# A change to a kernel

A Trainium2 kernel in raw Bass. Each change is traced through the code before it is run; then its result is given, and at the end why.

## The inputs

From the reference program:

~~~python
D_MODEL = 1024
BATCH = 1
SEQ = 1024
DEPTH = 1
DEC_BATCH = 8
DEC_SEQ = 1
PAST_LEN = 1024
PAGE_SIZE = 128
HEAD_DIM = 64
H_FOX = 6
H_SB = 6
FOX_W = H_FOX * HEAD_DIM
SB_W = H_SB * HEAD_DIM
D_LRU = D_MODEL - FOX_W - SB_W
LRU_BLOCKS = 4
LRU_BW = D_LRU // LRU_BLOCKS
LRU_C = 8.0
LRU_CONV = 4
D_FF = 2816
FFN_CONV = 3
Q_BLOCK = 128
DN_ALPHA = (2 * DEPTH) ** 0.25
DN_BETA = (8 * DEPTH) ** -0.25
LN_EPS = 1e-5
FGATE_BIAS = 3.0
IN_SIZES = (FOX_W, FOX_W, FOX_W, H_FOX, SB_W, SB_W, SB_W, D_LRU, D_LRU)
IN_SCALES = (1.0, 1.0, DN_BETA, 1.0, 1.0, 1.0, DN_BETA, 1.0, 1.0)
IN_SPLITS = tuple(int(v) for v in np.cumsum(IN_SIZES)[:-1])
kernel_name = "hybrid_fox_sb_rglru_step"
~~~

The reference program's inputs, by name, type and shape:

~~~text
x_prompt: float32 [1, 1024, 1024]
x_sample: float32 [8, 1, 1024]
cache_fox_k: float32 [1, 80, 128, 6, 64]
cache_fox_v: float32 [1, 80, 128, 6, 64]
cache_fox_logf: float32 [1, 80, 128, 6]
cache_sb_k: float32 [1, 80, 128, 6, 64]
cache_sb_v: float32 [1, 80, 128, 6, 64]
state_lru_h: float32 [1, 8, 256]
state_lru_conv: float32 [1, 8, 3, 256]
state_ffn_conv: float32 [1, 8, 2, 2816]
page_table: int32 [8, 8]
c_prompt: float32 [1, 1024]
c_sample: float32 [8, 1024]
w_ada: float32 [1, 1024, 6144]
b_ada: float32 [1, 6144]
w_in: float32 [1, 1024, 2822]
b_fgate: float32 [1, 6]
w_lru_conv: float32 [1, 4, 256]
b_lru_conv: float32 [1, 256]
w_rgate: float32 [1, 4, 64, 64]
b_rgate: float32 [1, 256]
w_igate: float32 [1, 4, 64, 64]
b_igate: float32 [1, 256]
lru_lambda: float32 [1, 256]
w_out: float32 [1, 1024, 1024]
ln1_g: float32 [1, 1024]
ln1_b: float32 [1, 1024]
w_up: float32 [1, 1024, 5632]
w_ffn_conv: float32 [1, 3, 2816]
b_ffn_conv: float32 [1, 2816]
w_down: float32 [1, 2816, 1024]
ln2_g: float32 [1, 1024]
ln2_b: float32 [1, 1024]
~~~

## The kernel

This version passes the check below. Parts that the changes do not touch are left out, as marked.

~~~python
import concourse.bass as bass
from concourse import mybir
from concourse.alu_op_type import AluOpType as ALU
from contextlib import ExitStack
F32 = mybir.dt.float32
F32R = mybir.dt.float32r
I32 = mybir.dt.int32
ACT = mybir.ActivationFunctionType
AX = mybir.AxisListType
ds = bass.ds
P = 128
def hybrid_step(nc, i, o):
    SEQ, D = i["x_prompt"].shape[1:]
    NB = i["x_sample"].shape[0]
    TOK = SEQ + NB
    NCH = 3
    CH = TOK // NCH
    KT = D // P
    TT = SEQ // P
    HD = i["cache_fox_k"].shape[4]
    H = i["cache_fox_k"].shape[3]
    W = H * HD
    WT = W // P
    DL = i["state_lru_h"].shape[2]
    LT = DL // P
    DFF = i["w_down"].shape[1]
    FT = DFF // P
    NPG = i["page_table"].shape[1]
    NPOOL = i["cache_fox_k"].shape[1]
    NC = NB + 1
    FQ, FK, FV, FG = 0, W, 2 * W, 3 * W
    SQ = FG + H
    SK, SV, XR = SQ + W, SQ + 2 * W, SQ + 3 * W
    XG = XR + DL
# ... lines 35 to 37 left out
    with ExitStack() as ctx:
        def sb(name, shape, dt=F32):
            return ctx.enter_context(nc.sbuf_tensor(name, shape, dt))
        def sem(name):
            return ctx.enter_context(nc.semaphore(name))
        def sems(name, n):
            return [sem(f"{name}{k}") for k in range(n)]
        qk_scr = nc.dram_tensor("qk_scr", [2, 2 * W, SEQ], F32).ap()
        f_scr = nc.dram_tensor("f_scr", [4, H, SEQ], F32).ap()
        sq_scr = nc.dram_tensor("sq_scr", [NB, 2 * W], F32).ap()
        psA = ctx.enter_context(nc.psum_tensor("psA", [P, 3, 512], F32))
        psB = ctx.enter_context(nc.psum_tensor("psB", [P, 3, 512], F32))
        psT = ctx.enter_context(nc.psum_tensor("psT", [P, 2, 512], F32))
        proj_ps = (psA, psB)
        ident = sb("ident", [P, P])
        acts_hi = sb("acts_hi", [P, KT, TOK], F32R)
        acts_lo = sb("acts_lo", [P, KT, TOK], F32R)
        modT = sb("modT", [P, 6 * KT, NC])
        NVA = 6 * KT + 4 * LT + 4 * LT + 2 * KT
        NVB = 4 * FT
        NVC = NB * 3 * LT + NB * LT
        NVD = NB * 2 * FT
# ... lines 60 to 64 left out
        misc = sb("misc", [P, TOK])
# ... lines 66 to 70 left out
        def sbA(name, shape, dt=F32):
            return stA.enter_context(nc.sbuf_tensor(name, shape, dt))
# ... lines 73 to 85 left out
        A_ADA = 0
        A_WLC = 6 * KT
        A_BLC = A_WLC + 4 * LT
        A_BR = A_BLC + LT
        A_BI = A_BR + LT
        A_LAM = A_BI + LT
        A_L1G = A_LAM + LT
        A_L1B = A_L1G + KT
        A_WFC = NVA
        A_BFC = NVA + 3 * FT
        A_SLC = NVA + NVB
        A_SLH = A_SLC + NB * 3 * LT
        A_SFC = NVA + NVB + NVC
        st = ExitStack()
        def sb1(name, shape, dt=F32):
            return st.enter_context(nc.sbuf_tensor(name, shape, dt))
# ... lines 102 to 111 left out
        def sb2(name, shape, dt=F32):
            return st2.enter_context(nc.sbuf_tensor(name, shape, dt))
# ... lines 114 to 118 left out
        def sb3(name, shape, dt=F32):
            return st3.enter_context(nc.sbuf_tensor(name, shape, dt))
# ... lines 121 to 128 left out
        def sb4(name, shape, dt=F32):
            return st4.enter_context(nc.sbuf_tensor(name, shape, dt))
        k_st = sb4("k_st", [P, 2, SEQ], F32R)
        v_raw = sb4("v_raw", [P, 2, TT, HD])
        v_st = sb4("v_st", [P, 2, TT, 2 * HD], F32R)
        o_low = misc[:, 0:512]
        o_sum = misc[:, 512:1024]
        st5 = ExitStack()
        def sb5(name, shape, dt=F32):
            return st5.enter_context(nc.sbuf_tensor(name, shape, dt))
        fq_rows = sb5("fq_rows", [P, 2, SEQ], F32R)
        fk_rows = sb5("fk_rows", [P, 2, SEQ], F32R)
        probs = sb5("probs", [P, 3, SEQ])
        pt_hi = sb5("pt_hi", [P, 2, TT, P], F32R)
        pt_lo = sb5("pt_lo", [P, 2, TT, P], F32R)
        row_max = sb5("row_max", [P, 16])
        row_sum = sb5("row_sum", [P, 16])
        row_inv = sb5("row_inv", [P, 16])
        st5.close()
        st6 = ExitStack()
        def sb6(name, shape, dt=F32):
            return st6.enter_context(nc.sbuf_tensor(name, shape, dt))
# ... lines 151 to 159 left out
        def sb7(name, shape, dt=F32):
            return st7.enter_context(nc.sbuf_tensor(name, shape, dt))
# ... lines 162 to 194 left out
        def sb8(name, shape, dt=F32):
            return st8.enter_context(nc.sbuf_tensor(name, shape, dt))
# ... lines 197 to 203 left out
        GMAX = 6
        GROUPS = []
# ... lines 206 to 209 left out
        def sb9(name, shape, dt=F32):
            return st9.enter_context(nc.sbuf_tensor(name, shape, dt))
# ... lines 212 to 220 left out
        def sbB(name, shape, dt=F32):
            return stB.enter_context(nc.sbuf_tensor(name, shape, dt))
# ... lines 223 to 327 left out
        f_t = sem("f_t")
        f_h = sem("f_h")
        f_l = sem("f_l")
        f_o = sem("f_o")
        o_c = sem("o_c")
        o_x = sem("o_x")
        o_h = sem("o_h")
        o_l = sem("o_l")
        b_z = sem("b_z")
        b_c = sem("b_c")
        b_m = sem("b_m")
        b_e = sem("b_e")
        b_l = sem("b_l")
# ... lines 341 to 348 left out
        k_raw = w_raw[:, 2:4].rearrange("p a k n -> p a (k n)")
        q_hi = w_hi[:].rearrange("p a k n -> p a (k n)")
        q_lo = w_lo[:].rearrange("p a k n -> p a (k n)")
        F_STEPS = 2 * TT
        F_USES = [(s, b) for s in range(F_STEPS) for b in range(1 if s % TT < 4 else 2)]
        F_N = len(F_USES)
        def f_cum(s):
            return sum(1 for x, _ in F_USES if x <= s)
        B_ONE = [(c, kb, max(0, kb * P - 512 * c)) for c in range(2) for kb in range(4 * c + 3, -1, -1)]
        B_STEPS = [(par,) + x for x in B_ONE for par in range(2)]
        B_N = len(B_STEPS)
        B_LAST = [max(k for k, x in enumerate(B_STEPS) if x[0] == g % 2 and x[1] == g // 2) for g in range(4)]
        assert B_N % 4 == 0 and TT == 8
        SCALE = HD ** -0.5
        BIG = 40.0
        LN_EXP = "natural_log_exp_and_others"
        R_CONV = 7 * LT + 1
        R_LOGA = R_CONV + 4 + LT
        R_ONE = R_LOGA + 3
        R_COLS = R_ONE + 2 + LT + 2 + 1
        R_ROWS = R_COLS + 4
        D_SELF, D_MAX, D_MIN = 4, 8, 10
        D_FOX, D_SB, D_P = D_MIN + 3, D_MIN + 6, D_MIN + 7
        D_ACC = D_P + 1
        D_LAST = D_ACC + 4
        def y_bank(tt):
            return (psT[:, 0:2], psB[:, 1:3])[tt % 2]
        V_BANKS = [psA[:, 0], psA[:, 1], psA[:, 2], psB[:, 0], psB[:, 1], psB[:, 2], psT[:, 0], psT[:, 1]]
        def z_bank(k):
            return (psA[:, 0], psB[:, 0], psT[:, 0])[k % 3]
        block = ctx.enter_context(nc.Block())
        FG_N = 6 * WT
        ADA1 = 2 * KT * P // 512
        ADA2 = 4 * KT * P // 512
        ADA_IN = ADA2 - 2 * WT
        NSMALL = 16
        pools = (i["cache_fox_k"][0].rearrange("n t h d -> n t (h d)"),
                 i["cache_sb_k"][0].rearrange("n t h d -> n t (h d)"))
        ALPHA = 2.0 ** 0.25
        EPS = 1e-5
        NF = [sum(GROUPS[:k]) for k in range(len(GROUPS) + 1)]
# ... lines 390 to 399 left out
        def v_pages(engine, b, kind):
            for p in range(NPG):
                page = engine.value_load(table[0:1, ds(b * NPG + p, 1)], min_val=0, max_val=NPOOL - 1)
                engine.wait_ge(d_v, 2 * NPG * b + NPG * kind + p + 1)
                engine.dma_start(v_page[:, kind, p], vpools[kind][ds(page, 1)].rearrange("a t w -> (a t) w")).then_inc(s_vl[NPG * kind + p], 16)
        @block.sync
        def _(sp):
            small = 0
            def load(dst, src):
                nonlocal small
                small += 16
                sp.dma_start(dst, src).then_inc(s_small, 16)
# ... lines 412 to 437 left out
            def ada_load(n, slot):
                sp.wait_ge(s_amm, n - 1)
                sp.dma_start(w_ada1[:, slot], w_ada[:, :, ds(n * 512, 512)]).then_inc(s_al[slot], 16)
            def w_load(n, slot, col):
                sp.wait_ge(s_wlo, n + 1)
                sp.dma_start(w_raw[:, slot], w_in[:, :, ds(col, P)]).then_inc(s_wl[slot], 16)
# ... lines 444 to 449 left out
            def pages(u, b, kind):
                sp.wait_ge(s_km, 8 * u + 8)
                sp.dma_start(q_row[:, kind], sq_scr[ds(b, 1), kind * W:kind * W + W].to_broadcast([P, W])).then_inc(s_ql[kind], 16)
                for p in range(NPG):
                    page = sp.value_load(table[0:1, ds(b * NPG + p, 1)], min_val=0, max_val=NPOOL - 1)
                    sp.wait_ge(s_kfree, 8 * u + p + 1)
                    if kind == 0:
                        sp.dma_start(lf_pages[:, p, ds(b, 1), :].rearrange("p a h -> p (a h)"),
                                     i["cache_fox_logf"][0][ds(page, 1)].rearrange("a t h -> (a t) h")).then_inc(s_lf, 16)
                    sp.dma_start(k_page[:, p], pools[kind][ds(page, 1)].rearrange("a t w -> (a t) w")).then_inc(s_kl[p], 16)
            def q_tile(t, columns):
                for j in range(2):
                    w_load(2 * t + j + 2, j, columns[j])
                    ada_load(ADA1 + ADA_IN + 2 * t + j, j)
# ... lines 464 to 468 left out
            def kv_tile(t, columns):
                for j in range(4):
                    if columns[j] is None:
                        sp.wait_ge(s_wlo, FG_N + 1)
                        sp.dma_start(w_raw[:, 0, :, 0:H], w_in[:, :, FG:FG + H]).then_inc(s_wl[0], 16)
                    else:
                        w_load(2 * WT + 4 * t + j + 2, j % 2, columns[j])
                    if j == 0:
                        sp.wait_ge(s_sq, 16)
                    pages(4 * t + j, 2 * t + j // 2, j % 2)
# ... lines 479 to 494 left out
            def qkv_load(fox, t, par):
                hd = 2 * t + par
                row = hd * HD + (0 if fox else W)
                for half in range(2):
                    sp.dma_start(q_raw[half * HD:half * HD + HD, par], qk_scr[0, ds(row, HD)]).then_inc(s_hl[par], 16)
                    sp.dma_start(k_raw[half * HD:half * HD + HD, par], qk_scr[1, ds(row, HD)]).then_inc(s_hl[par], 16)
                v = o["p_fox_v" if fox else "p_sb_v"][0, 0].rearrange("(t p) h d -> p t h d", p=P)
                sp.dma_start(v_raw[:, par], v[:, :, ds(hd, 1)].rearrange("p t a d -> p t (a d)")).then_inc(s_hl[par], 16)
            def f_load(t, par):
                hd = 2 * t + par
                sp.dma_start(fq_rows[0:2, par].bitcast(F32), f_scr[0:2, ds(hd, 1)].rearrange("n a s -> n (a s)")).then_inc(s_fl[par], 16)
                sp.dma_start(fk_rows[2:4, par].bitcast(F32), f_scr[2:4, ds(hd, 1)].rearrange("n a s -> n (a s)")).then_inc(s_fl[par], 16)
# ... lines 507 to 539 left out
            def g_load(m, slot, src, nk=KT):
                sp.wait_ge(g_ws, m + 1)
                sp.dma_start(w_raw[:, slot, 0:nk], src).then_inc(g_wl[slot], 16)
# ... lines 543 to 595 left out
        def _(pool):
# ... lines 597 to 612 left out
            def unit(u, kind, round_):
                for p in range(NPG):
                    if p == 0:
                        pool.wait_ge(s_ql[kind], 16 * round_)
                    pool.wait_ge(s_kl[p], 16 * (u + 1))
                    last = nc.gpsimd.tensor_tensor(k_page[:, p], k_page[:, p], q_row[:, kind], ALU.mult)
                    last.then_inc(s_km, 1)
# ... lines 620 to 633 left out
            with pool.Fori(0, WT) as t:
                for x in range(B_N):
                    par, c, kb, q0 = B_STEPS[x]
                    pool.wait_ge(b_h, B_N * t + x + 1)
                    nc.gpsimd.tensor_tensor(w_lo2[:, x % 2, q0:512], z_w[:, x % 4, q0:512], w_hi2[:, x % 2, q0:512].bitcast(F32),
                                            ALU.subtract).then_inc(b_lo, 1)
            with pool.Fori(0, NB) as b:
                v_pages(pool, b, 1)
            for n in range(2 * KT):
                f, cols = n % KT, slice(n // KT * 512, n // KT * 512 + 512)
                pool.wait_ge(n_hi, n + 1)
                nc.gpsimd.tensor_tensor(acts_lo[:, f, cols], h2_full[:, n % 2], acts_hi[:, f, cols].bitcast(F32), ALU.subtract).then_inc(n_lo, 1)
            pool.wait_ge(y_b, 48)
            for tt in range(TT + 1):
# ... lines 648 to 651 left out
        def _(dve):
# ... lines 653 to 664 left out
            dve.wait_ge(s_vte, 3)
            def mod_evict(n, chunk, bank):
                dve.wait_ge(s_atr, n + 1)
                nc.vector.tensor_tensor(modT[:, ds(4 * chunk, 4)], bank.rearrange("p (k c) -> p k c", c=NC),
                                        vecT[:, ds(4 * chunk, 4)].rearrange("p (k c) -> p k c", c=1).to_broadcast([P, 4, NC]),
                                        ALU.add).then_inc(s_aev, 1)
# ... lines 671 to 674 left out
            def split(n, half, round_, cols=P):
                dve.wait_ge(s_wl[half], 16 * round_)
                dve.wait_ge(s_pm, n + 1)
                nc.vector.tensor_copy(w_hi[:, half, :, 0:cols], w_raw[:, half, :, 0:cols]).then_inc(s_whi, 1)
                dve.wait_ge(s_whi, n + 1)
                nc.vector.tensor_tensor(w_lo[:, half, :, 0:cols], w_raw[:, half, :, 0:cols], w_hi[:, half, :, 0:cols].bitcast(F32),
                                        ALU.subtract).then_inc(s_wlo, 1)
            split(0, 0, 1)
            for h in range(2):
                for f in range(KT):
                    n = h * KT + f
                    dve.wait_ge(s_hf, n + 1)
                    nc.vector.tensor_copy(acts_hi[:, f, h * 512:h * 512 + 512], h_full[:, n % 2]).then_inc(s_hhi, 1)
                    dve.wait_ge(s_hhi, n + 1)
                    nc.vector.tensor_tensor(acts_lo[:, f, h * 512:h * 512 + 512], h_full[:, n % 2],
                                            acts_hi[:, f, h * 512:h * 512 + 512].bitcast(F32), ALU.subtract).then_inc(s_hlo, 1)
            dve.wait_ge(s_vt, 3)
            dve.wait_ge(s_one, 1)
# ... lines 693 to 695 left out
            dve.wait_ge(s_hs, 2)
            nc.vector.tensor_copy(acts_hi[:, :, SEQ:TOK], hs_full[:]).then_inc(s_hs, 1)
            dve.wait_ge(s_hs, 3)
            nc.vector.tensor_tensor(acts_lo[:, :, SEQ:TOK], hs_full[:], acts_hi[:, :, SEQ:TOK].bitcast(F32), ALU.subtract).then_inc(s_hs, 1)
            for n in range(ADA1, ADA1 + ADA_IN - 1):
                mod_evict(n, n, psT[:, 1, 0:4 * NC])
            def reduce(u, kind, b):
                for p in range(NPG):
                    dve.wait_ge(s_km, 8 * u + p + 1 + 2 * NPG)
                    nc.vector.tensor_reduce(scores[:, kind, p, ds(b, 1), :].rearrange("p a h -> p (a h)"),
                                            k_page[:, p].rearrange("p (h d) -> p h d", d=HD),
                                            AX.X, ALU.add).then_inc(s_kfree, 1)
# ... lines 708 to 717 left out
            V = nc.vector
            def step(ins):
                ins.then_inc(s_fc, 1)
            def gates_logit():
                dve.wait_ge(s_const, 2)
                V.tensor_copy(ident_r[:], ident[:])
                V.tensor_copy(mask_r[:], mask_f[:]).then_inc(s_cr, 1)
                dve.wait_ge(s_c, 48)
                dve.wait_ge(s_pe, FG_N + 3)
                step(V.tensor_scalar(fg_y[:], fgT, bfg[:, 0:1], -1.0, ALU.add, ALU.mult))
                dve.wait_ge(s_fc, 1)
                step(V.tensor_scalar(fg_e[:], fg_y[:], BIG, None, ALU.min))
            def gates_log():
                dve.wait_ge(s_fa, 2)
                step(V.tensor_tensor(fg_e[:], fg_e[:], fg_y[:], ALU.max))
                dve.wait_ge(s_fc, 3)
                step(V.tensor_scalar(lgT[:], fg_e[:], -1.0, None, ALU.mult))
            def gates_sum():
                dve.wait_ge(s_fc, 4)
                step(V.tensor_tensor_scan(fcum[:], ones[0:H].to_broadcast([H, SEQ]), lgT[:, 0:SEQ], 0.0, ALU.mult, ALU.add))
                dve.wait_ge(s_fc, 5)
                step(V.tensor_copy(fparts[:, 0], fcum[:]))
                dve.wait_ge(s_fc, 6)
                step(V.tensor_tensor(fparts[:, 1], fcum[:], fparts[:, 0].bitcast(F32), ALU.subtract))
                step(V.tensor_scalar(fparts[:, 2], fparts[:, 0].bitcast(F32), -1.0, None, ALU.mult))
                dve.wait_ge(s_fc, 7)
                step(V.tensor_scalar(fparts[:, 3], fparts[:, 1].bitcast(F32), -1.0, None, ALU.mult))
# ... lines 745 to 763 left out
            def build_qk(m, par):
                dve.wait_ge(s_hl[par], 16 * 5 * (m + 1))
                V.tensor_scalar(q_hi[:, par], q_raw[:, par], SCALE, None, ALU.mult)
                V.tensor_copy(k_st[:, par], k_raw[:, par]).then_inc(s_bh[par], 1)
                dve.wait_ge(s_bh[par], 2 * m + 1)
                V.scalar_tensor_tensor(out=q_lo[:, par], in0=q_raw[:, par], scalar=SCALE, in1=q_hi[:, par].bitcast(F32),
                                       op0=ALU.mult, op1=ALU.subtract)
                V.tensor_tensor(k_st[HD:P, par], k_raw[HD:P, par], k_st[HD:P, par].bitcast(F32), ALU.subtract)
            def build_v(m, par):
                V.tensor_copy(v_st[:, par, :, 0:HD], v_raw[:, par]).then_inc(s_bh[par], 1)
                dve.wait_ge(s_bh[par], 2 * m + 2)
                V.tensor_tensor(v_st[:, par, :, HD:2 * HD], v_raw[:, par], v_st[:, par, :, 0:HD].bitcast(F32), ALU.subtract).then_inc(s_b, 1)
            def build(m, par):
                build_qk(m, par)
                build_v(m, par)
            def out_bank(g, n, par, tile, q0, bank):
                r = slice(par * HD, par * HD + HD)
                dve.wait_ge(o_c, n + 1)
                V.tensor_tensor(o_sum[r], bank[0:HD], o_low[r], ALU.add).then_inc(o_x, 1)
                dve.wait_ge(o_x, n + 1)
                V.tensor_copy(acts_hi[r, ds(tile, 1), q0:q0 + 512].rearrange("p a n -> p (a n)"), o_sum[r]).then_inc(o_h, 1)
                dve.wait_ge(o_h, n + 1)
                V.tensor_tensor(acts_lo[r, ds(tile, 1), q0:q0 + 512].rearrange("p a n -> p (a n)"), o_sum[r],
                                acts_hi[r, ds(tile, 1), q0:q0 + 512].rearrange("p a n -> p (a n)").bitcast(F32), ALU.subtract).then_inc(o_l, 1)
            build(0, 0)
            dve.wait_ge(s_fs, 64)
            dve.wait_ge(s_lo_, 32)
            with dve.Fori(0, WT) as t:
                for s in range(F_STEPS + 5):
                    if s < F_STEPS:
                        dve.wait_ge(f_s, F_STEPS * t + s + 1)
                        nk = (s % TT + 1) * P
                        ps = proj_ps[s % 2][:, 0:2].rearrange("p a n -> p (a n)")[:, 0:nk]
                        V.tensor_reduce(row_max[:, s:s + 1], ps, AX.X, ALU.max, negate=True).then_inc(f_m, 1)
                    if 1 <= s < F_STEPS + 1:
                        x = s - 1
                        dve.wait_ge(f_e, F_STEPS * t + x + 1)
                        V.reciprocal(row_inv[:, x:x + 1], row_sum[:, x:x + 1]).then_inc(f_r, 1)
                        dve.wait_ge(f_r, F_STEPS * t + x + 1)
                        nk = (x % TT + 1) * P
                        V.tensor_scalar(probs[:, x % 3, 0:nk], probs[:, x % 3, 0:nk], row_inv[:, x:x + 1], None, ALU.mult).then_inc(f_n, 1)
                    if 2 <= s < F_STEPS + 2:
                        x = s - 2
                        for u, (y, b) in enumerate(F_USES):
                            if y == x:
                                nb = min(4, x % TT + 1 - 4 * b)
                                dve.wait_ge(f_h, F_N * t + u + 1)
                                V.tensor_tensor(pt_lo[:, x % 2, 4 * b:4 * b + nb], psT[:, b, 0:nb * P].rearrange("p (k n) -> p k n", n=P),
                                                pt_hi[:, x % 2, 4 * b:4 * b + nb].bitcast(F32), ALU.subtract).then_inc(f_l, 1)
                    if s >= 7 and (s - 4) % 4 == 3:
                        g = (s - 4) // 4
                        out_bank(g, 4 * t + g, g // 2, t, g % 2 * 512, proj_ps[g % 2][:, 2])
                    if s == 3:
                        dve.wait_ge(f_o, F_STEPS * t)
                        build(t, 1)
                    if s == TT + 3:
                        dve.wait_ge(f_o, F_STEPS * t + TT)
                        build(t + 1, 0)
            def stick_breaking(t, last_one):
                for k in range(B_N + 5):
# ... lines 824 to 830 left out
                    if 2 <= k < B_N + 2:
                        x = k - 2
                        par, c, kb, q0 = B_STEPS[x]
                        dve.wait_ge(b_k, B_N * t + x + 1)
                        dve.wait_ge(b_lo, B_N * t + max(0, x - 3))
                        V.tensor_tensor(z_w[:, x % 4, q0:512], z_s[:, x % 4, q0:512], proj_ps[par][:, 2, q0:512], ALU.subtract).then_inc(b_t, 1)
                    if 4 <= k < B_N + 4:
                        x = k - 4
                        par, c, kb, q0 = B_STEPS[x]
                        dve.wait_ge(b_w, B_N * t + x + 1)
                        dve.wait_ge(b_o, B_N * t + max(0, x - 1))
                        V.tensor_copy(w_hi2[:, x % 2, q0:512], z_w[:, x % 4, q0:512]).then_inc(b_h, 1)
                    if 1 <= k < B_N + 1:
                        x = k - 1
                        par, c, kb, q0 = B_STEPS[x]
                        dve.wait_ge(b_l, B_N * t + x + 1)
                        V.tensor_tensor(z_sp[:, x % 4, q0:512], z_e[:, x % 3, q0:512], z_s[:, x % 4, q0:512], ALU.max).then_inc(b_s, 1)
                    for g in range(4):
                        if k == min(B_LAST[g] + 5, B_N + 4):
                            out_bank(g, 4 * WT + 4 * t + g, g % 2, WT + t, g // 2 * 512, proj_ps[g % 2][:, 1])
                if not last_one:
                    dve.wait_ge(b_o, B_N * t + B_N)
                    for par in range(2):
                        build_v(WT + t + 1, par)
            build(WT, 1)
            with dve.Fori(0, WT - 1) as t:
# ... lines 857 to 861 left out
            def dstep(ins):
                nonlocal dd
                dd += 1
                ins.then_inc(d_d, 1)
                dve.wait_ge(d_d, dd)
# ... lines 867 to 913 left out
            def rstep(ins):
                nonlocal rd
                rd += 1
                ins.then_inc(r_d, 1)
                dve.wait_ge(r_d, rd)
# ... lines 919 to 935 left out
            def v_units(t):
                for i4 in range(NB // 2):
                    for kind in range(2):
                        u = NB * t + 2 * i4 + kind
                        dve.wait_ge(d_v, NPG * (u + 3))
                        dve.wait_ge(d_ac, u + 7)
                        b = NB // 2 * t + i4
                        V.scalar_tensor_tensor(out=d_acc[:, kind], in0=V_BANKS[2 * i4 + kind][0:R48, 0:W], scalar=d_grp[:, b:b + 1],
                                               in1=d_acc[:, kind], op0=ALU.mult, op1=ALU.add).then_inc(d_ac, 1)
# ... lines 945 to 971 left out
            def g_split(m, slot, round_, nk=KT):
                dve.wait_ge(g_wl[slot], 16 * round_)
                dve.wait_ge(g_pm, m + 1)
                V.tensor_copy(w_hi[:, slot, 0:nk], w_raw[:, slot, 0:nk]).then_inc(g_wh, 1)
                dve.wait_ge(g_wh, m + 1)
                V.tensor_tensor(w_lo[:, slot, 0:nk], w_raw[:, slot, 0:nk], w_hi[:, slot, 0:nk].bitcast(F32), ALU.subtract).then_inc(g_ws, 1)
            g_split(0, 0, 1)
            v_units(1)
# ... lines 980 to 991 left out
            def col(ap):
                return ap.rearrange("p a n -> p (a n)")
            with dve.Fori(0, KT // 2) as t:
                for j in range(2):
                    m = 2 * t + j
                    g_split(m + 1, 1 - j, t + 1 + j)
                    dve.wait_ge(m_ev, m + 1)
                    V.tensor_tensor(resT[:, ds(m, 1), SEQ:TOK], proj_ps[j][:, 2:3, CH - NB:CH], modT[:, ds(2 * KT + m, 1), 1:NC], ALU.mult).then_inc(g_ev[j], 1)
            k1 = slice(4 * KT, 5 * KT)
            V.tensor_tensor(ln_f[:, 0], vecT[:, A_L1G:A_L1G + KT], modT[:, k1, 0], ALU.mult)
# ... lines 1002 to 1006 left out
            def norm_rows(n, rows, src, sem_, sq, inc0):
                st = ln_st[0:rows, n % 2]
                for c in range(2):
                    last = V.bn_stats(st[:, 6 * c:6 * c + 6], src[:, 512 * c:512 * c + 512])
                last.then_inc(sem_, 1)
                dve.wait_ge(sem_, inc0 + 1)
                V.bn_aggr(st[:, 12:14], st[:, 0:12]).then_inc(sem_, 1)
                dve.wait_ge(sem_, inc0 + 2)
                V.tensor_scalar(st[:, 14:15], st[:, 13:14], EPS, None, ALU.add).then_inc(sem_, 1)
                dve.wait_ge(sq, n + 1)
                V.reciprocal(st[:, 15:16], st[:, 14:15]).then_inc(sem_, 1)
                dve.wait_ge(sem_, inc0 + 4)
            def halves(h):
                for f in range(KT):
                    n = h * KT + f
                    dve.wait_ge(n_h, n + 1)
                    V.tensor_copy(acts_hi[:, f, h * 512:h * 512 + 512], h2_full[:, n % 2]).then_inc(n_hi, 1)
# ... lines 1024 to 1044 left out
            def over_b(ap):
                return ap.rearrange("p (k a) -> p k a", a=1).to_broadcast([P, KT, NB])
# ... lines 1047 to 1061 left out
            def wc(n, F):
                return vecT[:, ds(A_WFC + n * FT + F, 1)]
            def conv(k, F):
                dve.wait_ge(g_ev[0], KT // 2 * (k + 1) + F + 2)
                V.tensor_scalar(u_c[:], u_a[:], wc(2, F), vecT[:, ds(A_BFC + F, 1)], ALU.mult, ALU.add).then_inc(u_d, 1)
                dve.wait_ge(u_d, 3 * F + 1)
                for n in (1, 0):
                    d = 2 - n
                    V.scalar_tensor_tensor(out=u_c[:, d:SEQ], in0=u_a[:, 0:SEQ - d], scalar=wc(n, F), in1=u_c[:, d:SEQ], op0=ALU.mult, op1=ALU.add)
                    V.scalar_tensor_tensor(out=u_c[:, SEQ:TOK], in0=sfc[:, :, n, ds(F, 1)].rearrange("p b a -> p (b a)"), scalar=wc(n, F),
                                           in1=u_c[:, SEQ:TOK], op0=ALU.mult, op1=ALU.add).then_inc(u_d, 1)
                    if n == 1:
                        dve.wait_ge(u_d, 3 * F + 2)
            def gated(k, f, F):
                dve.wait_ge(u_g_, F + 1)
                dve.wait_ge(g_pm, G_UP0[k] + 2 * f + 4)
                V.tensor_tensor(u_g[:].rearrange("p (c n) -> p c n", c=NCH), u_g[:].rearrange("p (c n) -> p c n", c=NCH),
                                psB[:, :, 0:CH], ALU.mult).then_inc(g_ev[1], 1)
                dve.wait_ge(g_ev[1], KT // 2 * (k + 1) + F + 2)
                V.tensor_copy(g_hi[:, ds(f, 1)], u_g[:].rearrange("p (a n) -> p a n", a=1)).then_inc(u_h, 1)
                dve.wait_ge(u_h, F + 1)
                V.tensor_tensor(g_lo[:, ds(f, 1)], u_g[:].rearrange("p (a n) -> p a n", a=1), g_hi[:, ds(f, 1)].bitcast(F32), ALU.subtract).then_inc(u_l, 1)
            def up(k, f):
                F = NF[k] + f
                round_ = KT // 2 * (k + 1) + F + 1
                g_split(G_UP0[k] + 2 * f + 1, 1, round_)
                if not (isinstance(f, int) and f == 0):
                    gated(k, f - 1, F - 1)
                g_split(G_UP0[k] + 2 * f + 2, 0, round_ + 1)
                conv(k, F)
            def down(k, t, last):
                for j in range(2):
                    m = 2 * t + j
                    M = G_DN0[k] + m
# ... lines 1096 to 1133 left out
            for c in range(2):
                dve.wait_ge(y_f, c + c + 1)
                nf = FT // 2
                bank = (psA, psB)[c]
                V.tensor_copy(ffn_rows[:, c * nf:(c + 1) * nf], bank[0:2 + NB].rearrange("p a n -> p (a n)")[:, 0:nf * P].rearrange("p (f n) -> p f n", n=P)).then_inc(y_f, 1)
        @block.scalar
        def _(act):
            act.wait_ge(s_csil, 1)
            nc.scalar.activation(c_rows, c_half, ACT.Tanh).then_inc(s_ctanh, 1)
            def mod_rows(n, slot, bank):
                act.wait_ge(s_amm, n + 1)
                if not isinstance(n, int) or n >= 2:
                    act.wait_ge(s_atr, n - 1)
                nc.scalar.activation(ada_rows[:, slot], bank[0:NC], ACT.Copy).then_inc(s_arow, 1)
            for n in range(ADA1):
                mod_rows(n, n % 2, psA[:, n % 2])
# ... lines 1150 to 1160 left out
            def evict(n, half, dst, rows=P, samples=False):
                act.wait_ge(s_pm, n + 3)
                if samples:
                    nc.scalar.activation(smpT[:, ds(n, 1), :].rearrange("p a b -> p (a b)"), proj_ps[half][:, NCH - 1, CH - NB:CH], ACT.Copy)
                nc.scalar.activation(dst.rearrange("p (c n) -> p c n", c=NCH), proj_ps[half][0:rows, :, 0:CH], ACT.Copy).then_inc(s_pe, 1)
            with act.Fori(0, WT) as t:
                for j in range(2):
# ... lines 1168 to 1180 left out
            def tok_evict(t, j):
                m = 4 * t + j
                act.wait_ge(s_tt, m + 2)
                act.wait_ge(s_so[j % 2], 16 * (2 * t + j // 2))
                nc.scalar.activation(tok_out[:, j % 2].rearrange("p (a t) n -> p a (t n)", a=2), psT[:], ACT.Copy).then_inc(s_te, 1)
                act.wait_ge(s_te, m + 2)
                act.dma_start(toks[j][:, :, ds(P * t, P)], tok_out[:, j % 2]).then_inc(s_so[j % 2], 16)
            with act.Fori(0, WT) as t:
                for j in range(4):
                    n = 2 * WT + 4 * t + j
                    act.wait_ge(s_st[j % 2], 16 * (WT + t + (1 if j >= 2 else 0)))
                    evict(n, j % 2, tile_out[:, j % 2], samples=True)
                    if j < 2:
# ... lines 1194 to 1211 left out
            for n in range(1, 2 * LT):
                evict(FG_N + 1 + n, (n + 1) % 2, (xrT, xgT)[n % 2][:, n // 2])
            def low_half(n, par, bank):
                act.wait_ge(o_x, n)
                nc.scalar.activation(o_low[par * HD:par * HD + HD], bank[HD:P], ACT.Copy).then_inc(o_c, 1)
            with act.Fori(0, WT) as t:
                for s in range(F_STEPS + 5):
                    if 2 <= s < F_STEPS + 2:
                        x = s - 2
                        act.wait_ge(f_o, F_STEPS * t + max(0, x - 1))
                        for u, (y, b) in enumerate(F_USES):
                            if y == x:
                                nb = min(4, x % TT + 1 - 4 * b)
                                act.wait_ge(f_t, F_N * t + u + 1)
                                nc.scalar.activation(pt_hi[:, x % 2, 4 * b:4 * b + nb], psT[:, b, 0:nb * P].rearrange("p (k n) -> p k n", n=P),
                                                     ACT.Copy).then_inc(f_h, 1)
                    if s < F_STEPS:
                        act.wait_ge(f_m, F_STEPS * t + s + 1)
                        act.wait_ge(f_t, F_N * t + (f_cum(s - 3) if s >= 3 else 0))
                        nk = (s % TT + 1) * P
                        ps = proj_ps[s % 2][:, 0:2].rearrange("p a n -> p (a n)")[:, 0:nk]
                        nc.scalar.activation(probs[:, s % 3, 0:nk], ps, ACT.Exp, bias=row_max[:, s:s + 1],
                                             accum_out=row_sum[:, s:s + 1]).then_inc(f_e, 1)
                    if s >= 7 and (s - 4) % 4 == 3:
                        g = (s - 4) // 4
                        act.wait_ge(f_o, F_STEPS * t + 4 * g + 4)
                        low_half(4 * t + g, g // 2, proj_ps[g % 2][:, 2])
            with act.Fori(0, WT) as t:
                for k in range(B_N + 5):
                    if k < B_N:
                        par, c, kb, q0 = B_STEPS[k]
                        act.wait_ge(b_z, B_N * t + k + 1)
                        act.wait_ge(b_t, B_N * t + max(0, k - 3))
                        nc.scalar.activation(z_s[:, k % 4, q0:512], z_bank(k)[:, q0:512], ACT.Copy).then_inc(b_c, 1)
                    if 1 <= k < B_N + 1:
# ... lines 1247 to 1254 left out
                        par, c, kb, q0 = B_STEPS[x]
                        act.wait_ge(b_t, B_N * t + x + 1)
                        nc.scalar.activation(z_w[:, x % 4, q0:512], z_w[:, x % 4, q0:512], ACT.Exp).then_inc(b_w, 1)
                    for g in range(4):
                        if k == min(B_LAST[g] + 5, B_N + 4):
                            act.wait_ge(b_o, B_N * t + B_LAST[g] + 1)
                            low_half(4 * WT + 4 * t + g, g % 2, proj_ps[g % 2][:, 1])
            A = nc.scalar
            act.wait_ge(d_d, D_MAX)
            act.preload_act_table_set(LN_EXP)
            A.activation(d_f[:], d_f[:], ACT.Exp, bias=d_small[:, 0:1], accum_out=d_small[:, 1:2]).then_inc(d_a, 1)
            act.wait_ge(d_d, D_MIN)
            A.activation(d_e[:], d_e[:], ACT.Exp).then_inc(d_a, 1)
# ... lines 1268 to 1295 left out
            def roots(n, rows, d, q, count):
                act.wait_ge(d, count)
                A.activation(ln_st[0:rows, n % 2, 14:15], ln_st[0:rows, n % 2, 14:15], ACT.Sqrt).then_inc(q, 1)
            act.wait_ge(n_k, 2)
            for tt in range(TT + 1):
                roots(tt, P if tt < TT else NB, n_r, n_q, 6 * tt + 4)
                if tt in (3, TT):
                    h = 0 if tt == 3 else 1
                    for f in range(KT):
# ... lines 1305 to 1308 left out
                        if n >= 2:
                            act.wait_ge(n_lo, n - 1)
                        A.activation(h2_full[:, n % 2], bank, ACT.Identity, bias=ln_f[:, 1, f:f + 1], scale=ln_f[:, 0, f:f + 1]).then_inc(n_h, 1)
            act.wait_ge(n_s, 6)
            for k, gs in enumerate(GROUPS):
                with act.Fori(0, gs) as f:
                    F = NF[k] + f
# ... lines 1316 to 1331 left out
        def _(pe):
# ... lines 1333 to 1348 left out
            def ada(w, dst):
                for k in range(KT):
                    last = nc.tensor.matmul(dst[0:NC], cT[:, k], w[:, k], start=k == 0, stop=k == KT - 1)
                last.then_inc(s_amm, 1)
            def ada_turn(slot, dst):
                for m in range(4):
                    last = nc.tensor.transpose(dst[:, m * NC:(m + 1) * NC], ada_rows[:, slot, m * P:(m + 1) * P], ident[0:NC, 0:NC])
                last.then_inc(s_atr, 1)
# ... lines 1357 to 1390 left out
            def project(n, half, cols=P):
                pe.wait_ge(s_wlo, n + 3)
                pe.wait_ge(s_pe, n + 1)
                for k in range(KT):
                    for w, a in ((w_hi, acts_hi), (w_hi, acts_lo), (w_lo, acts_hi)):
                        for c in range(NCH):
                            last = nc.tensor.matmul(proj_ps[half][0:cols, c, 0:CH], w[:, half, k, 0:cols], a[:, k, c * CH:(c + 1) * CH],
                                                    start=k == 0 and w is w_hi and a is acts_hi, stop=k == KT - 1 and w is w_lo)
                last.then_inc(s_pm, 1)
# ... lines 1400 to 1418 left out
            def to_tokens(t, j):
                pe.wait_ge(s_pe, 2 * WT + 4 * t + j + 3)
                pe.wait_ge(s_te, 4 * t + j + 1)
                for q in range(TT):
                    last = nc.tensor.transpose(psT[:, q // 4, q % 4 * P:q % 4 * P + P], tile_out[:, j % 2, q * P:(q + 1) * P], ident[:])
                last.then_inc(s_tt, 1)
# ... lines 1425 to 1446 left out
            with pe.Fori(0, WT) as t:
                for s in range(F_STEPS + 3):
                    if s < F_STEPS:
                        par, qb = s // TT, s % TT
                        if qb == 0:
                            pe.wait_ge(s_b, 2 * t + par + 3)
                            pe.wait_ge(s_fl[par], 32 * (t + 1))
                        pe.wait_ge(f_e, F_STEPS * t + max(0, s - 1))
                        rows = slice(qb * P, qb * P + P)
                        for c in range(qb // 4 + 1):
# ... lines 1457 to 1465 left out
                    if 2 <= s < F_STEPS + 2:
                        x = s - 2
                        pe.wait_ge(f_n, F_STEPS * t + x + 1)
                        for u, (y, b) in enumerate(F_USES):
                            if y == x:
                                before = [v for v in range(u) if F_USES[v][1] == b]
                                pe.wait_ge(f_l, F_N * t + (before[-1] + 1 if before else 0))
                                for kb in range(4 * b, min(4 * b + 4, x % TT + 1)):
                                    last = nc.tensor.transpose(psT[:, b, kb % 4 * P:kb % 4 * P + P], probs[:, x % 3, kb * P:kb * P + P], ident[:])
                                last.then_inc(f_t, 1)
                    if s >= 3:
                        x = s - 3
                        par, qb = x // TT, x % TT
                        pe.wait_ge(f_l, F_N * t + f_cum(x))
                        if qb % 4 == 0:
                            pe.wait_ge(o_x, 4 * t + max(0, x // 4 - 1))
                        for kb in range(qb + 1):
                            for part in (pt_hi, pt_lo):
                                last = nc.tensor.matmul(proj_ps[x // 4 % 2][:, 2, qb % 4 * P:qb % 4 * P + P], v_st[:, par, kb], part[:, x % 2, kb],
                                                        start=kb == 0 and part is pt_hi, stop=kb == qb and part is pt_lo)
                        last.then_inc(f_o, 1)
            with pe.Fori(0, WT) as t:
                pe.wait_ge(s_b, H + 2 * t + 4)
                for k in range(-1, B_N + 5):
                    if k + 1 < B_N:
                        x = k + 1
                        par, c, kb, q0 = B_STEPS[x]
                        pe.wait_ge(b_c, B_N * t + max(0, x - 2))
                        qs = slice(512 * c + q0, 512 * c + 512)
                        bank = z_bank(x)[:, q0:512]
# ... lines 1496 to 1513 left out
                                         skip_group_check=True).then_inc(b_k, 1)
                    if k >= 5:
                        x = k - 5
                        par, c, kb, q0 = B_STEPS[x]
                        pe.wait_ge(b_lo, B_N * t + x + 1)
                        if kb == 4 * c + 3:
                            pe.wait_ge(o_x, 4 * WT + 4 * t + (0 if c == 0 else par + 1))
                        nc.tensor.matmul(proj_ps[par][:, 1, q0:512], v_st[:, par, kb], w_hi2[:, x % 2, q0:512], start=kb == 4 * c + 3, stop=False,
                                         skip_group_check=True)
                        nc.tensor.matmul(proj_ps[par][:, 1, q0:512], v_st[:, par, kb], w_lo2[:, x % 2, q0:512], start=False, stop=kb == 0,
                                         skip_group_check=True).then_inc(b_o, 1)
            pe.wait_ge(o_x, 4 * 2 * WT)
            pe.sem_inc(d_v, 2 * NPG)
            pe.wait_ge(s_kfree, NPG + 2 * NB * NPG)
            pe.wait_ge(s_lf, 16 * NB * NPG)
            for p in range(NPG):
                dst = slice(p % 4 * P, p % 4 * P + P)
                nc.tensor.transpose(psA[0:R48, p // 4, dst], scores[:, 0, p].rearrange("p b h -> p (b h)"), ident[:])
# ... lines 1532 to 1548 left out
            def v_products(t):
                for i4 in range(NB // 2):
                    for kind in range(2):
                        if (t, 2 * i4 + kind) == (0, 7):
                            pe.wait_ge(d_d, D_ACC)
                        for p in range(NPG):
                            pe.wait_ge(s_vl[NPG * kind + p], 16 * (NB // 2 * t + i4 + 1))
                            nc.tensor.matmul(V_BANKS[2 * i4 + kind][0:R48, 0:W], d_p[:, kind, p], v_page[:, kind, p],
                                             start=p == 0, stop=p == NPG - 1).then_inc(d_v, 1)
# ... lines 1558 to 1577 left out
            pe.wait_ge(r_d, R_COLS)
            for t in range(LT):
                last = nc.tensor.transpose(psA[0:4 + 2 * NB, 0, t * P:(t + 1) * P], lru_cols[:, t], ident[:])
            last.then_inc(r_p, 1)
            pe.wait_ge(r_d, R_ROWS)
            pe.wait_ge(d_d, D_LAST)
            pe.wait_ge(o_l, 4 * 2 * WT)
            def g_project(m, half, round_, hi, lo, nk=KT, gated_=None):
                pe.wait_ge(g_ws, m + 3)
                pe.wait_ge(g_ev[half], round_)
                for k in range(nk):
                    if k == nk - 1 and gated_ is not None:
                        pe.wait_ge(u_l, gated_)
                    for w, a in ((w_hi, hi), (w_hi, lo), (w_lo, hi)):
                        for c in range(NCH):
                            last = nc.tensor.matmul(proj_ps[half][:, c, 0:CH], w[:, half, k], a[:, k, c * CH:(c + 1) * CH],
                                                    start=k == 0 and w is w_hi and a is hi, stop=k == nk - 1 and w is w_lo)
                last.then_inc(g_pm, 1)
# ... lines 1596 to 1602 left out
            def to_rows(tt, dst, src):
                cols = slice(tt * P, tt * P + P) if tt < TT else slice(SEQ, TOK)
                for f in range(KT):
                    last = nc.tensor.transpose(dst[0:cols.stop - cols.start, f // 4, f % 4 * P:f % 4 * P + P], src[:, f, cols], ident[:])
                return last
# ... lines 1608 to 1652 left out
_INS = ["x_prompt", "x_sample", "cache_fox_k", "cache_fox_v", "cache_fox_logf", "cache_sb_k", "cache_sb_v",
# ... lines 1654 to 1656 left out
def _out_shapes(a):
    d, b, s = a["w_in"].shape[0], a["x_prompt"].shape[0], a["x_prompt"].shape[1]
    nb = a["x_sample"].shape[0]
    h, hd = a["cache_fox_k"].shape[3:]
    dl, ff = a["state_lru_h"].shape[2], a["w_down"].shape[1]
    out = [("y_prompt", a["x_prompt"].shape), ("y_sample", a["x_sample"].shape)]
    for pre, n, t in (("p", b, s), ("s", nb, 1)):
        out += [(pre + "_fox_k", (d, n, t, h, hd)), (pre + "_fox_v", (d, n, t, h, hd)), (pre + "_fox_logf", (d, n, t, h)),
                (pre + "_sb_k", (d, n, t, h, hd)), (pre + "_sb_v", (d, n, t, h, hd)), (pre + "_lru_h", (d, n, dl)),
                (pre + "_lru_conv", (d, n, a["state_lru_conv"].shape[2], dl)), (pre + "_ffn_conv", (d, n, a["state_ffn_conv"].shape[2], ff))]
    return out
def kernel(**inputs):
# ... lines 1669 to 1673 left out
    ins = {n: nc.dram_tensor(f"in_{n}", arrays[f"in_{n}"].shape, mybir.dt.from_np(arrays[f"in_{n}"].dtype), kind="ExternalInput").ap()
           for n in _INS}
    shapes = _out_shapes({n: arrays[f"in_{n}"] for n in _INS})
    outs = {n: nc.dram_tensor(f"out_{n}", list(s), F32, kind="ExternalOutput").ap() for n, s in shapes}
# ... lines 1678 to 1681 left out
~~~

## The check

Each version is built for the chip and then run in the instruction-level simulator with its race detector on. The run must end, and the outputs must be finite and agree with the reference within bounds. A version can fail by a data race, a semaphore race, a deadlock, NaN or inf, wrong values, a read of memory that it has not written, or a refusal by the build. The simulator fills memory that was never written with NaN and refuses most reads of bytes that still belong to an earlier tile.

## Change 1, to the kernel above

~~~diff
--- before.py
+++ after.py
@@ -139,8 +139,7 @@
         fq_rows = sb5("fq_rows", [P, 2, SEQ], F32R)
         fk_rows = sb5("fk_rows", [P, 2, SEQ], F32R)
         probs = sb5("probs", [P, 3, SEQ])
-        pt_hi = sb5("pt_hi", [P, 2, TT, P], F32R)
-        pt_lo = sb5("pt_lo", [P, 2, TT, P], F32R)
+        pt = sb5("pt", [P, 2, TT, 2, P], F32R)
         row_max = sb5("row_max", [P, 16])
         row_sum = sb5("row_sum", [P, 16])
         row_inv = sb5("row_inv", [P, 16])
@@ -331,6 +330,7 @@
         f_o = sem("f_o")
         o_c = sem("o_c")
         o_x = sem("o_x")
+        o_y = sem("o_y")
         o_h = sem("o_h")
         o_l = sem("o_l")
         b_z = sem("b_z")
@@ -352,6 +352,7 @@
         F_STEPS = 2 * TT
         F_USES = [(s, b) for s in range(F_STEPS) for b in range(1 if s % TT < 4 else 2)]
         F_N = len(F_USES)
+        F_BANKS = F_STEPS // 2
         def f_cum(s):
             return sum(1 for x, _ in F_USES if x <= s)
         B_ONE = [(c, kb, max(0, kb * P - 512 * c)) for c in range(2) for kb in range(4 * c + 3, -1, -1)]
@@ -776,7 +777,21 @@
             def build(m, par):
                 build_qk(m, par)
                 build_v(m, par)
-            def out_bank(g, n, par, tile, q0, bank):
+            def fox_bank(n, par, tile, q0, bank):
+                r = slice(par * HD, par * HD + HD)
+                dve.wait_ge(o_l, n)
+                dve.wait_ge(o_c, n + 1)
+                V.tensor_tensor(o_sum[r], bank[0:HD], o_low[r], ALU.add).then_inc(o_x, 1)
+                dve.wait_ge(o_x, n + 1)
+                parts = o_sum[r].rearrange("p (q e n) -> p q e n", q=2, e=2)
+                V.tensor_tensor(parts[:, :, 0], parts[:, :, 0], parts[:, :, 1], ALU.add).then_inc(o_y, 1)
+                dve.wait_ge(o_y, n + 1)
+                hi = acts_hi[r, ds(tile, 1), q0:q0 + 2 * P].rearrange("p a (q n) -> p (a q) n", q=2)
+                lo = acts_lo[r, ds(tile, 1), q0:q0 + 2 * P].rearrange("p a (q n) -> p (a q) n", q=2)
+                V.tensor_copy(hi, parts[:, :, 0]).then_inc(o_h, 1)
+                dve.wait_ge(o_h, n + 1)
+                V.tensor_tensor(lo, parts[:, :, 0], hi.bitcast(F32), ALU.subtract).then_inc(o_l, 1)
+            def out_bank(n, par, tile, q0, bank):
                 r = slice(par * HD, par * HD + HD)
                 dve.wait_ge(o_c, n + 1)
                 V.tensor_tensor(o_sum[r], bank[0:HD], o_low[r], ALU.add).then_inc(o_x, 1)
@@ -808,11 +823,11 @@
                             if y == x:
                                 nb = min(4, x % TT + 1 - 4 * b)
                                 dve.wait_ge(f_h, F_N * t + u + 1)
-                                V.tensor_tensor(pt_lo[:, x % 2, 4 * b:4 * b + nb], psT[:, b, 0:nb * P].rearrange("p (k n) -> p k n", n=P),
-                                                pt_hi[:, x % 2, 4 * b:4 * b + nb].bitcast(F32), ALU.subtract).then_inc(f_l, 1)
-                    if s >= 7 and (s - 4) % 4 == 3:
-                        g = (s - 4) // 4
-                        out_bank(g, 4 * t + g, g // 2, t, g % 2 * 512, proj_ps[g % 2][:, 2])
+                                V.tensor_tensor(pt[:, x % 2, 4 * b:4 * b + nb, 1], psT[:, b, 0:nb * P].rearrange("p (k n) -> p k n", n=P),
+                                                pt[:, x % 2, 4 * b:4 * b + nb, 0].bitcast(F32), ALU.subtract).then_inc(f_l, 1)
+                    if s >= 5 and s % 2 == 1:
+                        g = (s - 5) // 2
+                        fox_bank(F_BANKS * t + g, g // (TT // 2), t, g % (TT // 2) * 2 * P, proj_ps[g % 2][:, 2])
                     if s == 3:
                         dve.wait_ge(f_o, F_STEPS * t)
                         build(t, 1)
@@ -847,7 +862,7 @@
                         V.tensor_tensor(z_sp[:, x % 4, q0:512], z_e[:, x % 3, q0:512], z_s[:, x % 4, q0:512], ALU.max).then_inc(b_s, 1)
                     for g in range(4):
                         if k == min(B_LAST[g] + 5, B_N + 4):
-                            out_bank(g, 4 * WT + 4 * t + g, g % 2, WT + t, g // 2 * 512, proj_ps[g % 2][:, 1])
+                            out_bank(F_BANKS * WT + 4 * t + g, g % 2, WT + t, g // 2 * 512, proj_ps[g % 2][:, 1])
                 if not last_one:
                     dve.wait_ge(b_o, B_N * t + B_N)
                     for par in range(2):
@@ -1223,7 +1238,7 @@
                             if y == x:
                                 nb = min(4, x % TT + 1 - 4 * b)
                                 act.wait_ge(f_t, F_N * t + u + 1)
-                                nc.scalar.activation(pt_hi[:, x % 2, 4 * b:4 * b + nb], psT[:, b, 0:nb * P].rearrange("p (k n) -> p k n", n=P),
+                                nc.scalar.activation(pt[:, x % 2, 4 * b:4 * b + nb, 0], psT[:, b, 0:nb * P].rearrange("p (k n) -> p k n", n=P),
                                                      ACT.Copy).then_inc(f_h, 1)
                     if s < F_STEPS:
                         act.wait_ge(f_m, F_STEPS * t + s + 1)
@@ -1232,10 +1247,10 @@
                         ps = proj_ps[s % 2][:, 0:2].rearrange("p a n -> p (a n)")[:, 0:nk]
                         nc.scalar.activation(probs[:, s % 3, 0:nk], ps, ACT.Exp, bias=row_max[:, s:s + 1],
                                              accum_out=row_sum[:, s:s + 1]).then_inc(f_e, 1)
-                    if s >= 7 and (s - 4) % 4 == 3:
-                        g = (s - 4) // 4
-                        act.wait_ge(f_o, F_STEPS * t + 4 * g + 4)
-                        low_half(4 * t + g, g // 2, proj_ps[g % 2][:, 2])
+                    if s >= 5 and s % 2 == 1:
+                        g = (s - 5) // 2
+                        act.wait_ge(f_o, F_STEPS * t + 2 * g + 2)
+                        low_half(F_BANKS * t + g, g // (TT // 2), proj_ps[g % 2][:, 2])
             with act.Fori(0, WT) as t:
                 for k in range(B_N + 5):
                     if k < B_N:
@@ -1258,7 +1273,7 @@
                     for g in range(4):
                         if k == min(B_LAST[g] + 5, B_N + 4):
                             act.wait_ge(b_o, B_N * t + B_LAST[g] + 1)
-                            low_half(4 * WT + 4 * t + g, g % 2, proj_ps[g % 2][:, 1])
+                            low_half(F_BANKS * WT + 4 * t + g, g % 2, proj_ps[g % 2][:, 1])
             A = nc.scalar
             act.wait_ge(d_d, D_MAX)
             act.preload_act_table_set(LN_EXP)
@@ -1477,12 +1492,11 @@
                         x = s - 3
                         par, qb = x // TT, x % TT
                         pe.wait_ge(f_l, F_N * t + f_cum(x))
-                        if qb % 4 == 0:
-                            pe.wait_ge(o_x, 4 * t + max(0, x // 4 - 1))
+                        if qb % 2 == 0:
+                            pe.wait_ge(o_x, F_BANKS * t + max(0, x // 2 - 1))
                         for kb in range(qb + 1):
-                            for part in (pt_hi, pt_lo):
-                                last = nc.tensor.matmul(proj_ps[x // 4 % 2][:, 2, qb % 4 * P:qb % 4 * P + P], v_st[:, par, kb], part[:, x % 2, kb],
-                                                        start=kb == 0 and part is pt_hi, stop=kb == qb and part is pt_lo)
+                            last = nc.tensor.matmul(proj_ps[x // 2 % 2][:, 2, qb % 2 * 2 * P:(qb % 2 + 1) * 2 * P], v_st[:, par, kb],
+                                                    pt[:, x % 2, kb].rearrange("p e n -> p (e n)"), start=kb == 0, stop=kb == qb)
                         last.then_inc(f_o, 1)
             with pe.Fori(0, WT) as t:
                 pe.wait_ge(s_b, H + 2 * t + 4)
@@ -1517,12 +1531,12 @@
                         par, c, kb, q0 = B_STEPS[x]
                         pe.wait_ge(b_lo, B_N * t + x + 1)
                         if kb == 4 * c + 3:
-                            pe.wait_ge(o_x, 4 * WT + 4 * t + (0 if c == 0 else par + 1))
+                            pe.wait_ge(o_x, F_BANKS * WT + 4 * t + (0 if c == 0 else par + 1))
                         nc.tensor.matmul(proj_ps[par][:, 1, q0:512], v_st[:, par, kb], w_hi2[:, x % 2, q0:512], start=kb == 4 * c + 3, stop=False,
                                          skip_group_check=True)
                         nc.tensor.matmul(proj_ps[par][:, 1, q0:512], v_st[:, par, kb], w_lo2[:, x % 2, q0:512], start=False, stop=kb == 0,
                                          skip_group_check=True).then_inc(b_o, 1)
-            pe.wait_ge(o_x, 4 * 2 * WT)
+            pe.wait_ge(o_x, (F_BANKS + 4) * WT)
             pe.sem_inc(d_v, 2 * NPG)
             pe.wait_ge(s_kfree, NPG + 2 * NB * NPG)
             pe.wait_ge(s_lf, 16 * NB * NPG)
@@ -1581,7 +1595,7 @@
             last.then_inc(r_p, 1)
             pe.wait_ge(r_d, R_ROWS)
             pe.wait_ge(d_d, D_LAST)
-            pe.wait_ge(o_l, 4 * 2 * WT)
+            pe.wait_ge(o_l, (F_BANKS + 4) * WT)
             def g_project(m, half, round_, hi, lo, nk=KT, gated_=None):
                 pe.wait_ge(g_ws, m + 3)
                 pe.wait_ge(g_ev[half], round_)
~~~

### Trace

1. The hunks in order.
   - `pt [P,2,TT,2,P]` F32R replaces `pt_hi` and `pt_lo`.
   - Semaphore `o_y` is new; `F_BANKS = F_STEPS // 2` = 8.
   - DVE: new `fox_bank`; `out_bank` loses its `g` argument.
   - DVE: the low part goes to `pt[..., 1]`; evacuation runs at odd `s >= 5`, on bank 2 of psA/psB.
   - DVE: the stick-breaking call uses base `F_BANKS * WT`.
   - ACT: the high part goes to `pt[..., 0]`; `low_half` follows the new schedule; the stick-breaking index moves.
   - PE: one 256-column matmul per `kb`; the `o_x` waits change, as do the final `o_x` and `o_l` waits.

2. Space and layout. The old pair took 2 × (2·8·128·4) = 16384 bytes per partition; `pt` takes 2·8·2·128·4 = 16384. Tiles after it in that stack keep their sizes and places. `pt[:, x % 2, kb]` is [P,2,128] with contiguous strides, so `p e n -> p (e n)` gives a legal 256-column moving operand. `pt[:, x%2, 4b:4b+nb, 1]` is [P,nb,128], which matches the rearranged `psT`.

3. Is every byte of `pt` written before PE reads it? For x=0, nb=1 writes kb 0, e=0 by ACT and e=1 by DVE. For x=5, b=0 writes kb 0..3 and b=1 has nb=2, so kb 4..5. For x=15, both b have nb=4. PE reads `kb in range(qb + 1)` after `f_l >= F_N*t + f_cum(x)`; each `f_l` follows an `f_h` wait in DVE, so both halves are covered. Slot reuse: ACT waits `f_o >= 16t + max(0, x-1)`; at x=2 that is 1, so x=0 has been consumed. At x=15 it is 14, so x=13 has. DVE writes its half after ACT's `f_h`, hence after the same wait.

4. Does the wider matmul stay in a bank? `qb % 2 * 2 * P` gives 0 or 256, and the end gives 256 or 512. That is one 2 KiB bank. Columns read as (q, e, n). Rows 0..63 hold v_hi products and 64..127 hold v_lo products, because `v_st` has 128 columns. The `start` of the second q clears written bits across the bank, as the Trainium skill's PSUM page says, but the first q's group has stopped by then: x=2g completes all its `kb` before x=2g+1 begins, and PE matmuls complete in program order. Data is not cleared. All four products are summed, as before.

5. Can PE overwrite a bank still being drained? Bank g%2, with g = x//2, was last used by g-2. PE waits `F_BANKS*t + max(0, g-1)`. For g=0, t=1: 8, so all banks of t=0 are drained. For g=1, t=1: 8 again, covering old g=7. For g=2, t=0: 1, so g=0 is drained. For g=7: 6, so g=5 is drained. `o_x` is incremented by the DVE add that reads `bank[0:HD]`, which itself follows `o_c`, so ACT's read of `bank[HD:P]` is also finished. ACT and DVE reads of that bank are serialized by `o_c`. No collision arises between PE and either reader.

6. Is the bank full when ACT reads it? ACT waits `f_o >= 16t + 2g + 2`. For g=0, 2 means x=0 and x=1. For g=3, 8; for g=7, 16. The odd `s` from 5 to 19 gives g=0..7, and the loop ends at s=20, so eight banks per t are drained.

7. Could the earlier evacuation deadlock? At s=5 DVE issues f_m(5), f_n(4) and the low part of x=3, then waits `o_c`. ACT at s=5 needs f_m(5) (issued) and `f_t` up to f_cum(3), then `f_o >= 2`. The latter comes from PE at s=4, whose needs are f_n for x=2 and f_l for x=1, both from DVE s=3. PE at s=7 (x=4) needs `o_x >= 1` from DVE s=5. At s=11, g=3 needs `f_o >= 8`, from PE s=10; that PV needs f_l of x=7, from DVE s=9. At s=19, `f_o >= 16` comes from PE s=18, needing f_l of x=15 from DVE s=17; PE s=17 (x=14) needs `o_x` of 6, from DVE s=15. Every dependency points to an earlier iteration, or to earlier work in the same one.

8. `fox_bank` hazards. `o_sum` is rewritten only after `o_l >= n`, so the previous reads are complete. The in-place add waits `o_x >= n+1`, which closes the read-after-write on `o_sum`; the skill's VectorE page demands such a semaphore. The copy waits `o_y >= n+1`; the subtraction waits `o_h >= n+1`. ACT rewrites `o_low` after `o_x >= n`. The in-place add has exactly matching output and first input, is fp32 `tensor_tensor` (no two-port mode), and all SBUF inputs start at the same partition `par*HD`. At the hand-over to stick-breaking, does `out_bank` n=24 lack an order on `o_sum`? It writes while the prior subtraction is earlier in the same FIFO engine, with the intervening `build(WT, 1)` waits on later DVE completions; the page says a held-free next op starts after the drain. `out_bank` calls of one `par` also end in a read then a write.

9. Placement. For g=5: par=1, q0 = 1·256; the queries are x=10,11, so qb=2,3, columns 256..511. Correct. `parts[:, :, 0]` is [64,2,128]; `hi` is `[64,1,256]` rearranged to [64,2,128], where the merged `a` has size 1, as in the existing `p a n -> p (a n)`. Shapes agree. `o_y` is written under its new name before any wait on it.

10. Totals. Fox gives 8·3 = 24, stick-breaking 4·3 = 12, total 36 = `(F_BANKS + 4) * WT`, for `o_x` and `o_l` alike. Stick-breaking uses 24+4t+g in DVE and ACT; PE waits 24+4t+(0 or par+1). `out_bank` now has five parameters and is called with five.

11. Unseen: parts of `stick_breaking`, the PE lines of its loop, and any hidden wait on these counters cannot be judged. The total of semaphores cannot be formed; one is added.

12. Weighing: no printed line yields a fault. The riskiest new access is PE reusing bank 2 after two steps instead of four; `pe.wait_ge(o_x, F_BANKS * t + max(0, x // 2 - 1))` closes it. The forecast is a pass.

Verdict before the run: it passes the check (chance of passing: 88 in 100).

### Result

The version passed the check.

## Why change 1 passed

A near version failed with a data race:

~~~text
RaceCondition: Single-core race (core 0)
WRITE(misc) without proper synchronization with prior op READ(misc) which is DVE instruction #360, but this WRITE is only synchronized with DVE instructions through #359.
Prior Instruction I-4468 : DVE TensorTensor out=[dt.float32r@acts_lo_set:R[DVE_tmp_4469][[8256, 64], [1, 256]]] in=[dt.float32@misc_set+66560:[[1032, 64], [256, 2], [1, 128]], dt.float32@acts_hi_set:R[DVE_tmp_4465][[8256, 64], [1, 256]]] op=AluOpType.subtract  update:S[o_l]++1
[cut]
~~~

From that version to this one:

~~~diff
--- before.py
+++ after.py
@@ -780,4 +780,5 @@
             def fox_bank(n, par, tile, q0, bank):
                 r = slice(par * HD, par * HD + HD)
+                dve.wait_ge(o_l, n)
                 dve.wait_ge(o_c, n + 1)
                 V.tensor_tensor(o_sum[r], bank[0:HD], o_low[r], ALU.add).then_inc(o_x, 1)
~~~

The weak place is the reuse of `o_sum`, a slice of `misc`, at the end of each head pair. Bank g=6 is drained at s=17 and g=7 at s=19. Both have `par` = 1, so they use the same rows. After g=6's final subtract, DVE has no `f_m`, `f_r`, `f_n` or `f_l` left to issue. For g=7, ACT's `low_half` needs only `f_o` and `o_x`, so the wait on `o_c` says nothing of that subtract. DVE itself had waited on `o_h`, hence on the copy just before it.

The near version's message fits exactly. The prior read is the subtract, instruction #360, updating `o_l`, while the write to `misc` is ordered only through #359. Offset 66560 is 64 × 1032 + 512, which is `o_sum` at partition 64. That the pair is g=6 then g=7 is likely; the printed text names no bank. `dve.wait_ge(o_l, n)` puts the add after that subtract. The rule comes from the message: the checker wants a read finished before a later DVE write of the same bytes.

In the kernel before the change, g=2 at s=15 was followed by `f_n` at s=16, and DVE's `f_h` wait at s=17 covered it before g=3 at s=19.

On a chip. No chip run of this version is shown, and a pass in the simulator leaves that open.

The trace in hindsight. Step 8 decided it: "`o_sum` is rewritten only after `o_l >= n`, so the previous reads are complete". Step 8 also holds a false statement: "the page says a held-free next op starts after the drain". The VectorE page says that an op that is not held starts earlier; at that hand-over the `s_bh` waits inside `build(WT, 1)` give the order. Step 11 left the hidden `stick_breaking` lines and PE lines open; the pass settles them for the simulator only.

To carry over. When a change drains a shared staging buffer more often, check the last trips of the loop, where the other work has run out: the next overwrite needs a wait that covers the final reader of the buffer, or an explicit drain, even when both are on VectorE.
